# A change to a kernel

A Trainium2 kernel in raw Bass. Each change is traced through the code before it is run; then its result is given, and at the end why.

## The inputs

From the reference program:

~~~python
D_MODEL = 2048
BATCH = 1
SEQ = 256
DEPTH = 1
CHUNK = 64
PLE_DIM = 256
DN_HEADS = 16
DN_HEAD_DIM = 128
DN_WIDTH = DN_HEADS * DN_HEAD_DIM
SHORT_CONV = 4
CONV_CH = D_MODEL
CONV_KERNEL = 31
N_BRANCHES = 2
EPS = 1e-6
IN_SIZES = (3 * DN_WIDTH,
            DN_WIDTH,
            DN_HEADS,
            DN_HEADS,
            2 * CONV_CH,
            CONV_CH,
            N_BRANCHES * D_MODEL)
IN_COLS = sum(IN_SIZES)
N_HEADS = 16
QK_NOPE_DIM = 128
ROPE_DIM = 64
V_HEAD_DIM = 128
Q_LORA_RANK = 512
KV_LORA_RANK = 512
MLA_WIDTH = N_HEADS * V_HEAD_DIM
CONV_WIDTH = D_MODEL
CONV_K = 3
ROPE_THETA = 10000.0
RMS_EPS = 1e-6
BLOCK_Q = 128
IN_SPLIT = [
    Q_LORA_RANK,
    KV_LORA_RANK,
    ROPE_DIM,
    MLA_WIDTH,
    CONV_WIDTH,
    CONV_WIDTH,
    CONV_WIDTH,
    CONV_WIDTH,
    D_MODEL,
    D_MODEL,
]
IN_TOTAL = sum(IN_SPLIT)
_drawn_inputs = setup_inputs
def setup_inputs(seed=0):
    out = dict(first_inputs(seed))
    for name, value in second_inputs(seed + 1).items():
        if name != "x":
            out[name + "_2"] = value
    return out
def setup_inputs(seed=0):
    import zlib
    import numpy as np
    out = dict(_drawn_inputs(seed))
    spreads = {}
    factors = {'b_gate': 8.0,
     'b_dw': 2.892,
     'ln_b': 6.536,
     'pre_norm_g_2': 2.822,
     'q_a_norm_g_2': 8.0,
     'kv_a_norm_g_2': 8.0,
     'post_norm_g_2': 5.432}
    for name, (base, spread) in spreads.items():
        noise = np.random.default_rng([zlib.crc32(name.encode()), seed]).standard_normal(out[name].shape)
        drawn = base * np.exp(spread * noise) if base else spread * noise
        out[name] = __import__('jax').numpy.asarray(drawn.astype(out[name].dtype))
    for name, factor in factors.items():
        out[name] = (out[name] * factor).astype(out[name].dtype)
    return out
~~~

## The kernel

This version passes the check below. Parts that the changes do not touch are left out, as marked.

~~~python
from contextlib import ExitStack
import concourse.bass as bass
from concourse import mybir
ALU = mybir.AluOpType
ACT = mybir.ActivationFunctionType
AX = mybir.AxisListType
F32 = mybir.dt.float32
F32R = mybir.dt.float32r
I32 = mybir.dt.int32
P = 128
TOK = 256
TT = TOK // P
D = 2048
KT = D // P
NB = 512
NJ = D // NB
# ... lines 17 to 24 left out
EPS = 1e-6
ROW_BYTES = 512
OWN_BYTES = 49 * 1024
HEADS, DK = 16, 128
SEQ_CHUNK = 64
GH = 4
# ... lines 31 to 37 stand in the diff
C_QKV = 0
C_Z = 3 * D
C_BA = C_Z + D
# ... lines 41 to 79 left out
SLOT_GAINS, SLOT_SC = R_LNG // ROW_SLOT, R_SC // ROW_SLOT
N_GAINS = R_CW2 + 3 - R_LNG
SLOTS = SLOT_SC + 2
# ... lines 83 to 89 stand in the diff
class Phase:
    def __init__(self, k0, h0, b0, iters, halves, blocks):
        self.k0, self.h0, self.b0, self.iters = k0, h0, b0, iters
        self.kn, self.hn, self.bn = len(halves), sum(n for n, _ in halves), blocks
def plan():
# ... lines 95 to 119 left out
    for name, iters, chunks, blocks in order:
        phases[name] = Phase(k, len(halves), b, iters, chunks, blocks)
        for _ in range(iters):
            for n, size in chunks:
                halves += [(k, x, size) for x in range(n)]
# ... lines 125 to 130 stand in the diff
    def __init__(self, eng, sem):
        self.eng, self.sem, self.n = eng, sem, 0
    def inc(self, ins):
        ins.then_inc(self.sem, 1)
        self.n += 1
    def wait(self, lag=0):
        if self.n > lag:
            self.eng.wait_ge(self.sem, self.n - lag)
    def link(self, ins):
        self.inc(ins)
        self.wait()
    def step(self):
        self.eng.sem_inc(self.sem, 1)
        self.n += 1
        self.wait()
# ... lines 146 to 150 left out
def build_layer(nc, t, out):
# ... lines 152 to 154 left out
    def sem(name):
        if name not in sems:
            sems[name] = ctx.enter_context(nc.semaphore(name))
        return sems[name]
# ... lines 159 to 176 left out
    with ctx:
# ... lines 178 to 180 left out
        same = sb("same", [P, P])
# ... lines 182 to 189 left out
        neg_half = sb("neg_half", [P, 1])
# ... lines 191 to 209 left out
        with ExitStack() as st:
# ... lines 211 to 241 left out
            rows = s1("rows", [P, TOK])
            rdiag = s1("rdiag", [P, TT, P])
        with ExitStack() as st:
# ... lines 245 to 249 left out
            qtok, qd = s1("qtok", [P, TT, GH, DK]), s1("qd", [P, TT, GH, DK])
            ktok, kb = s1("ktok", [P, TT, GH, DK]), s1("kb", [P, TT, GH, DK])
            kbe, ke = s1("kbe", [P, TT, GH, DK]), s1("ke", [P, TT, GH, DK])
            vb = s1("vb", [P, TT, GH, DK])
            sz = s1("sz", [P, TT, GH, DK])
            wq4 = s1("wq4", [P, 3, GH, SHORT])
            dcol = s1("dcol", [P, 12, TT, GH])
            degl = s1("degl", [P, TT, 2, GH])
            assert nc.sbuf_base <= own_end, (nc.sbuf_base, own_end)
            s1("pad_to_delta2", [P, max(1, (own_end - nc.sbuf_base) // 4)])
# ... lines 260 to 266 stand in the diff
            gm, us, wT, otok, osq = xs, qd, kbT, qT, kT
        with ExitStack() as st:
            gy = sb("gy", [P, TT, D], F32, st)
# ... lines 270 to 315 left out
        X = ctx.enter_context(nc.psum_tensor("aux", [P, 4, NB], F32))
# ... lines 317 to 319 left out
        def used(ph, hl, i=0):
# ... lines 321 to 325 left out
        def _(sp):
# ... lines 327 to 342 left out
            def rows(src):
                return src.rearrange("r (k c) -> (r k) c", c=P)
            def place(r, n):
                slot, at = divmod(r * KT, P)
                return crow[at:at + n * KT, slot]
            for r, name in ((R_GPRE, "g_pre"), (R_LNG, "ln_g"), (R_LNB, "ln_b")):
                sp.dma_start(place(r, 1), rows(t[name])).then_inc(sem("gains_rows_landed"), 16)
            sp.dma_start(place(R_GPRE2, 1), rows(t["pre_norm_g_2"].rearrange("(a n) -> a n", a=1))).then_inc(sem("gains_rows_landed"), 16)
            sp.dma_start(place(R_CW2, TAPS2), rows(t["conv_w_2"])).then_inc(sem("gains_rows_landed"), 16)
# ... lines 352 to 355 left out
            sp.dma_start(place(R_BDW, 1), rows(t["b_dw"])).then_inc(sem("rows_landed"), 16)
# ... lines 357 to 410 left out
        def _(pool):
# ... lines 412 to 416 left out
            pool.sem_inc(sem("mask_ready"), 1)
            c.link(g.memset(neg_half[:], -0.5))
            def rsqrt(dst, src, scale, ready, value, post=None, half=None, square=None):
# ... lines 420 to 428 left out
                pool.sem_inc(sem("rstd_ready"), 1)
# ... lines 430 to 450 left out
            pool.sem_inc(sem("mask_ready"), 1)
# ... lines 452 to 469 left out
            c.wait()
            pool.sem_inc(sem("mask_ready"), 1)
# ... lines 472 to 493 left out
            def inverse_norm(i, dst, src, n, post):
                pool.wait_ge(sem("qk_square"), i * 2 + (n + 1))
                c.step()
                c.link(g.tensor_scalar(dcol[:, dst], dcol[:, src], 0.25, EPS, ALU.mult, ALU.add))
                c.link(g.tensor_tensor(dcol[:, dst], dcol[:, dst], neg_half[:, 0:1].to_broadcast([P, TT, GH]), ALU.pow))
                c.link(g.tensor_scalar(dcol[:, dst], dcol[:, dst], post, None, ALU.mult))
            def columns_q(i):
                heads = bass.ds(i * GH, GH)
                inverse_norm(i, 0, 8, 0, 0.5 * DK ** -0.5)
                c.link(g.tensor_copy(dcol[:, 1], egc[:, :, heads]))
                c.link(g.tensor_copy(dcol[:, 3], beta[:, :, heads]))
                c.link(g.tensor_tensor(dcol[:, 4], dcol[:, 3], egc[:, :, heads], ALU.mult))
                c.link(g.tensor_copy(dcol[:, 5], kend[:, :, heads]))
                c.link(g.tensor_copy(dcol[:, 6], hbeta[:, :, heads]))
                c.link(g.tensor_copy(dcol[:, 7], glog[:, :, heads]))
            def columns_k(i, first):
                heads = bass.ds(i * GH, GH)
                inverse_norm(i, 2, 9, 1, 0.5)
                if not first:
                    pool.wait_ge(sem("scan_ready"), i * SCAN)
# ... lines 514 to 524 stand in the diff
                for n, tile in ((0, oh), (1, ol)):
                    pool.dma_start(oT_dram[n, bass.ds(d, 1)].rearrange("a p n -> p (a n)"),
                                   tile[:].rearrange("p a b -> p (a b)")).then_inc(sem("oT_out"), 16)
                pool.wait_ge(sem("oT_out"), 32 * (d + 1))
            def reload(src, dst, ph, i, q):
                pool.wait_ge(w_used, used(ph, ph.hn - 7 + 2 * q, i))
                for n, r in enumerate(dst):
                    pool.dma_start(r[:, CT * q:CT * (q + 1), :].rearrange("p a b -> p (a b)"), src[n, q]).then_inc(sem(f"operand_landed{q}"), 16)
            ln_out(0)
            ln_out(1)
            columns_q(0)
            ln_out(2)
# ... lines 537 to 554 stand in the diff
                reload(uT_dram, (r1h, r1l), PH["QKVZ"], NJ - 1, q)
            delta_out(NJ - 2)
            reload(uT_dram, (r1h, r1l), PH["QKVZ"], NJ - 1, NJ - 1)
# ... lines 558 to 562 left out
            load_gate(1, 0, 0)
            pool.wait_ge(sem("k_scaled"), NJ)
            load_gate(1, 1, 1)
# ... lines 566 to 575 stand in the diff
            reload(oT_dram, (r1h, r1l), PH["YB"], 0, 3)
            pool.wait_ge(sem("gy_ready"), NJ)
            load_gate(0, 1, 1)
# ... lines 579 to 597 left out
            for at in (0, 2 * P):
                m = amask[:, at:at + P]
                c.link(g.affine_select(out=m, in_=m, compare_op=ALU.is_ge, fill=-1e30, base=0, pattern=[[-1, P]], channel_multiplier=1))
            pool.sem_inc(sem("mask_ready"), 1)
            rsqrt(stat[:, 48:50], stat[:, 44:46], 1.0 / LORA, acc_free[0], freed(PH["QA"], 0))
            rsqrt(stat[:, 50:52], stat[:, 46:48], 1.0 / LORA, acc_free[1], freed(PH["KVA"], 0))
            pool.sem_inc(sem("ost_free"), 1)
            pool.sem_inc(sem("ct_free"), 1)
            c.restart()
            with pool.Fori(0, NJ) as i:
# ... lines 608 to 611 left out
                pool.sem_inc(sem("ost_free"), 1)
# ... lines 613 to 618 left out
                pool.sem_inc(sem("ct_free"), 1)
# ... lines 620 to 632 left out
        def _(act):
            c = Chain(act, sem("act_order"))
            A = nc.scalar.activation
            def split(h, i=0, hn=0, kn=0):
# ... lines 637 to 641 left out
                nc.scalar.copy(w_hi[:, h % HL, 0:n], raw[:, k % RAW, x * HALF:x * HALF + n]).then_inc(hi_ready, 1)
            def ahead(ph, hl, i=0):
                split(ph.h0 + hl + LEAD, i, ph.hn, ph.kn)
            def sig(ins, name, value):
                ins.then_inc(sem(name), 1)
                act.wait_ge(sem(name), value)
# ... lines 648 to 650 left out
            def x_scaled(q):
                A(xt[:, 0, q * NB:(q + 1) * NB], xt[:, 0, q * NB:(q + 1) * NB], ACT.Copy, scale=stat[:, 2:3]).then_inc(sem("xn0_ready"), 1)
            def stationary_hi(dst, kt, bank, scale_col, tr_sem, tr_value, hi_sem, hi_value):
                act.wait_ge(tr_sem, tr_value)
                c.inc(A(dst[:, kt], X[:, bank, 0:TOK], ACT.Copy, scale=scale_col[0]))
                sig(A(dst[:, kt + 1], X[:, bank, TOK:2 * TOK], ACT.Copy, scale=scale_col[1]), hi_sem, hi_value)
# ... lines 657 to 668 left out
            def decays_softplus():
# ... lines 670 to 674 left out
                act.sem_inc(sem("table_ready"), 1)
            def decays_exp():
# ... lines 677 to 680 left out
                act.sem_inc(sem("table_ready"), 1)
            def decays_kend():
                act.wait_ge(sem("prep_ready"), PREP_KEND)
                c.link(A(kend[:], kend[:], ACT.Exp))
                act.sem_inc(sem("table_ready"), 1)
            def rope_sines():
# ... lines 687 to 689 left out
                act.sem_inc(sem("table_ready"), 1)
# ... lines 691 to 781 left out
            def own(ph, hl, i, first):
# ... lines 783 to 792 left out
                for n, (evac, _, pad, (_, conv_end), silu, back) in enumerate(OWN):
                    if hl == evac:
# ... lines 795 to 797 left out
                        for x in range(TT):
                            nc.scalar.copy(praw[:, x], acc[:, n % 2, x]).then_inc(acc_free[n % 2], 1)
                    if hl == pad:
# ... lines 801 to 804 left out
                        sig(nc.scalar.copy(cpad[:, 2:4, SHORT - 1:], X[:, b + 1].rearrange("p (a b) -> p a b", a=2)),
                            "cpad_ready", i * 3 + (n + 1))
                    if hl == silu:
# ... lines 808 to 810 left out
                        sig(A(cth[:].rearrange("p t n -> p (t n)"), cy[:].rearrange("p h n -> p (h n)"), ACT.Tanh, scale=0.5),
                            "cth_ready", i * 3 + (n + 1))
            def values(i):
                act.wait_ge(sem("tok_tr"), i * 3 + 3)
                act.wait_ge(sem("cols_ready"), i + 1)
                for x in range(TT):
                    for h in range(GH):
                        ins = A(vb[:, x, h], X[:, 2 + x, h * DK:(h + 1) * DK], ACT.Copy, scale=dcol[:, 6, x, h:h + 1])
# ... lines 819 to 823 left out
            def bank_copies(dst, banks, tr, dv, name, per=2, at=0):
                for x in range(TT):
                    act.wait_ge(sem(tr), dv(per, at + x + 1))
                    sig(nc.scalar.copy(dst[:, x].rearrange("p h d -> p (h d)"), X[:, banks[x]]), name, dv(per, at + x + 1))
            def delta(hl, dv):
                if hl == 1:
                    bank_copies(kT, (0, 1), "kT_tr", dv, "kT_ready")
                if hl == 2:
                    act.wait_ge(sem("decay_done"), dv(1, 1))
                    sig(A(decT[:].rearrange("p t h i -> p (t h i)"), X[:, 0], ACT.Exp), "decT_ready", dv(1, 1))
                if hl == 4:
                    bank_copies(qT, (0, 1), "qT_tr", dv, "qT_ready")
                if hl == 5:
                    act.wait_ge(sem("tinv_tr"), dv(1, 1))
                    sig(nc.scalar.copy(tinv[:].rearrange("p t h i -> p (t h i)"), X[:, 2]), "tinv_ready", dv(1, 1))
# ... lines 839 to 859 stand in the diff
                        sig(A(oh[:, 2 * q:2 * q + 2], X[:, q].rearrange("p (a b) -> p a b", a=2), ACT.Copy, scale=pc2[:, R2_DN:R2_DN + 1]),
                            "oT_hi", dv(2, q + 1))
            ph = PH["QKVZ"]
            def ln_value(q, n):
# ... lines 864 to 869 left out
                for a in (2 * n % CT, 2 * n % CT + 1):
                    kt = CT * q + a
                    if n < 2:
                        ins = A(lnsq[:, a], y[:, kt], ACT.Identity, scale=pc[:, kt, R_LNG:R_LNG + 1], bias=pc[:, kt, R_LNB:R_LNB + 1])
                    else:
                        ins = A(lnt[:, a], y[:, kt], ACT.Tanh, scale=lnh[:, kt, 0:1], bias=lnh[:, kt, 1:2])
                    ins.then_inc(sem("ln_value"), 1)
            def ln_square(q, tile):
# ... lines 878 to 880 left out
                sig(A(tile[:].rearrange("p a b -> p (a b)"), y[:, CT * q:CT * (q + 1)].rearrange("p a b -> p (a b)"), ACT.Square), "ln_sq", q + 1)
# ... lines 882 to 931 left out
            def evac_square(dst, ssq, scratch, ph, bl, i, scale=lambda x: 1.0):
# ... lines 933 to 936 left out
                for x in range(TT):
                    A(scratch(x), dst(x), ACT.Square, accum_out=ssq(x)).then_inc(acc_free[s], 1)
# ... lines 939 to 953 left out
            for hl in range(ph.hn):
                ahead(ph, hl)
                if hl % 2:
                    act.wait_ge(w_used, used(ph, hl))
                    for s in range(2):
                        for x in range(TT):
                            nc.scalar.copy(e[:, x, (hl - 1 + s) * NB:(hl + s) * NB], acc[:, s, x]).then_inc(acc_free[s], 1)
# ... lines 961 to 1021 left out
            def heads_evac(dst, bl, i, n=NB):
                act.wait_ge(w_used, used(ph, 2 * bl + 1, i))
                for x in range(TT):
                    nc.scalar.copy(dst(x), acc[:, bl % 2, x, 0:n]).then_inc(acc_free[bl % 2], 1)
# ... lines 1026 to 1029 left out
            with act.Fori(0, ph.iters) as i:
                for hl in range(ph.hn):
# ... lines 1032 to 1051 left out
                    if hl == 16:
                        act.wait_ge(w_used, used(ph, 15, i))
                        for x in range(TT):
                            A(cg[:, x], acc[:, 0, x], ACT.Copy, scale=rstd2(x)).then_inc(acc_free[0], 1)
# ... lines 1056 to 1110 left out
        def _(dve):
# ... lines 1112 to 1114 left out
            def sig(ins, name, value):
                ins.then_inc(sem(name), 1)
                dve.wait_ge(sem(name), value)
            def split(h, i=0, hn=0):
# ... lines 1119 to 1122 left out
                V.tensor_tensor(w_lo[:, h % HL, 0:n], raw[:, k % RAW, x * HALF:x * HALF + n],
                                w_hi[:, h % HL, 0:n].bitcast(F32), ALU.subtract).then_inc(lo_ready, 1)
# ... lines 1125 to 1130 left out
            th = lambda tile: tile[:].rearrange("p t h d -> p (t h) d")
            col = lambda k: dcol[:, k].rearrange("p t h -> p (t h)")
            flat = lambda tile: tile[:].rearrange("p a b -> p (a b)")
            banks = lambda b: X[:, b:b + 2].rearrange("p b (h d) -> p (b h) d", h=GH)
            chunks = lambda b: X[:, b].rearrange("p (m d) -> p m d", d=SEQ_CHUNK)
            def gated(dst, tanh, s, done, free):
                dve.wait_ge(w_used, done)
                for x in range(TT):
                    V.scalar_tensor_tensor(dst(x), tanh(x), 1.0, acc[:, s, x], ALU.add, ALU.mult).then_inc(acc_free[s], 1)
                dve.wait_ge(acc_free[s], free)
            dve.sem_inc(lo_ready, LO_CREDIT)
            c.inc(V.memset(upad[:, :, 0:TAPS - 1], 0.0))
            c.wait()
            dve.sem_inc(sem("conv_done"), 1)
# ... lines 1145 to 1153 left out
            dve.sem_inc(sem("prep_ready"), 1)
# ... lines 1155 to 1157 left out
            def rope_angles():
# ... lines 1159 to 1169 left out
                dve.sem_inc(sem("prep_ready"), 1)
# ... lines 1171 to 1175 left out
            def columns():
# ... lines 1177 to 1183 left out
                dve.sem_inc(sem("prep_ready"), 1)
# ... lines 1185 to 1205 left out
            def decays_in():
# ... lines 1207 to 1215 left out
                dve.sem_inc(sem("prep_ready"), 1)
            def decays_log():
# ... lines 1218 to 1222 left out
                dve.sem_inc(sem("prep_ready"), 1)
            def decays_end():
# ... lines 1225 to 1229 left out
                dve.sem_inc(sem("prep_ready"), 1)
# ... lines 1231 to 1235 left out
            def gate_bias(kind, ph, bl, i, value):
                dve.wait_ge(sem("bias_landed"), 32 * value)
                dve.wait_ge(w_used, used(ph, 8 * bl + 7, i))
                for x in range(TT):
                    V.tensor_tensor((gtA, gtB)[kind][:, x], acc[:, kind, x], bgt[:, kind, :], ALU.add).then_inc(acc_free[kind], 1)
            def tap(k, cur, src, w, out):
                c.wait(tap.apart - 1)
# ... lines 1243 to 1272 left out
            with dve.Fori(0, ph.iters) as i:
# ... lines 1274 to 1286 left out
                c.wait()
                dve.sem_inc(sem("conv_done"), 1)
# ... lines 1289 to 1313 left out
            def ln_centered(q):
                dve.wait_ge(sem("rows_ready"), 1)
                V.tensor_tensor(q4(y, q), q4(y, q), row4, ALU.subtract).then_inc(sem("ln_centered"), 1)
# ... lines 1317 to 1320 left out
            for hl in range(ph.hn):
# ... lines 1322 to 1325 left out
                if 16 + hl == 44:
                    c.wait()
                    dve.sem_inc(sem("conv_done"), 1)
# ... lines 1329 to 1333 left out
            def own(ph, hl, i):
# ... lines 1335 to 1337 left out
                for n, (_, _, _, (conv, conv_end), silu, back) in enumerate(OWN):
                    if hl == conv:
                        dve.wait_ge(sem("cpad_ready"), i * 3 + (n + 1))
                    if conv <= hl <= conv_end:
                        steps, m = [(k, h) for k in range(SHORT) for h in range(GH)], conv_end - conv + 1
                        for k, h in steps[16 * (hl - conv) // m:16 * (hl - conv + 1) // m]:
                            c.wait(GH - 1)
# ... lines 1345 to 1349 left out
                    if hl == conv_end:
                        c.wait()
                        dve.sem_inc(sem("conv4_done"), 1)
# ... lines 1353 to 1359 left out
                if hl == 31:
                    dve.wait_ge(sem("cols_ready"), i + 1)
                    c.link(V.tensor_tensor(th(ktok), th(ktok), over(col(2), DK), ALU.mult))
                    c.link(V.tensor_tensor(th(kb), th(ktok), over(col(3), DK), ALU.mult))
                    dve.sem_inc(sem("kb_ready"), 1)
            def z_silu(ph, i):
                dve.wait_ge(sem("tanh_ready"), i + (TANH_Z + 1))
                gated(lambda x: sz[:, x].rearrange("p h d -> p (h d)"), lambda x: cth[:, x], 1, used(ph, 31, i), freed(ph, 3, i))
            def delta(hl, dv):
                if hl == 0:
                    sig(V.tensor_tensor(th(gm), rep(tri_c[:], TC2), over(col(7), SEQ_CHUNK), ALU.mult), "gm_ready", dv(1, 1))
                if hl == 2:
                    c.link(V.tensor_tensor(th(qtok), th(qtok), over(col(0), DK), ALU.mult))
                    sig(V.tensor_tensor(th(qd), th(qtok), over(col(1), DK), ALU.mult), "q_scaled", dv(1, 1))
                if hl == 8:
                    c.inc(V.tensor_tensor(th(kbe), th(ktok), over(col(4), DK), ALU.mult))
                if hl == 10:
                    sig(V.tensor_tensor(th(ke), th(ktok), over(col(5), DK), ALU.mult), "k_scaled", dv(1, 1))
                    c.wait()
                if hl == 1:
                    dve.wait_ge(sem("kbT_tr"), dv(1, 1))
                    sig(V.tensor_copy(th(kbT), banks(2)), "kbT_ready", dv(1, 1))
                if hl == 3:
                    dve.wait_ge(sem("B_done"), dv(1, 1))
                    dve.wait_ge(sem("decT_ready"), dv(1, 1))
                    sig(V.tensor_tensor(th(bf), chunks(2), th(decT), ALU.mult), "bf_ready", dv(1, 1))
                    c.inc(V.tensor_tensor(th(decT), th(decT), rep(tri_c[:], TC2), ALU.mult))
                    c.link(V.tensor_tensor(th(xs), th(bf), rep(m1u[:], TC2), ALU.mult))
                    sig(V.tensor_tensor(th(uinv), rep(ident_c[:], TC2), th(xs), ALU.subtract), "uinv_ready", dv(1, 1))
                if hl == 4:
                    dve.wait_ge(sem("qdT_tr"), dv(1, 1))
                    sig(V.tensor_copy(th(qdT), banks(2)), "qdT_ready", dv(1, 1))
# ... lines 1392 to 1399 stand in the diff
                        sig(V.tensor_tensor(th(xs), chunks(0), rep(lvl[:, l, :], TC2), ALU.mult), "xs_ready", dv(LEVELS, l + 1))
                    if hl == 7 + 2 * l:
                        dve.wait_ge(sem("ly_done"), dv(LEVELS, l + 1))
                        if l < LEVELS - 1:
# ... lines 1404 to 1406 left out
                            c.inc(V.tensor_tensor(late(th(uinv)), late(th(uinv)), late(chunks(0)), ALU.subtract))
                            ins = V.tensor_tensor(early(th(tinv)), early(th(tinv)), early(chunks(2)), ALU.subtract)
                        else:
                            for r in CHUNK_ROWS:
                                ins = V.tensor_tensor(th(uwide)[r, :, r], th(uinv)[r], chunks(0)[r], ALU.subtract)
                                if r.start == 0:
# ... lines 1413 to 1442 stand in the diff
                        sig(V.scalar_tensor_tensor(ol[:, 2 * q:2 * q + 2], X[:, q].rearrange("p (a b) -> p a b", a=2), pc2[:, R2_DN:R2_DN + 1],
                                                   oh[:, 2 * q:2 * q + 2].bitcast(F32), ALU.mult, ALU.subtract), "oT_lo", dv(2, q + 1))
# ... lines 1445 to 1447 left out
            dve.sem_inc(sem("conv4_done"), 1)
            for hl in range(ph.hn):
# ... lines 1450 to 1459 left out
                if hl == 4:
# ... lines 1461 to 1463 left out
                    c.wait()
                    dve.sem_inc(sem("rdiag_ready"), 1)
                if hl in LN_NORM:
                    ln_norm(LN_NORM.index(hl))
                if hl in LN_SILU:
                    q = LN_SILU.index(hl)
                    dve.wait_ge(sem("ln_value"), 2 * CT * (q + 1))
                    sig(V.scalar_tensor_tensor(lnt[:], lnt[:], 1.0, lnsq[:], ALU.add, ALU.mult), "ln_silu", q + 1)
# ... lines 1472 to 1487 left out
            def branch_b(j):
# ... lines 1489 to 1491 left out
                dve.sem_inc(sem("gy_ready"), 1)
# ... lines 1493 to 1555 left out
            def ple(j):
                js = slice(j * NB, (j + 1) * NB)
                dve.wait_ge(sem("tanh_ready"), TANH_PLE + j + 1)
                for x in range(TT):
                    V.scalar_tensor_tensor(e[:, x, js], pth[:, x], 1.0, e[:, x, js], ALU.add, ALU.mult).then_inc(acc_free[j % 2], 1)
                dve.wait_ge(acc_free[j % 2], freed(ph, j))
                dve.sem_inc(sem("ple_gated"), 1)
# ... lines 1563 to 1613 left out
            for hl in range(PH["KVA"].hn):
# ... lines 1615 to 1625 left out
                if hl == 3:
# ... lines 1627 to 1630 left out
                    c.wait()
# ... lines 1632 to 1640 left out
            with dve.Fori(0, ph.iters) as i:
                for hl in range(ph.hn):
# ... lines 1643 to 1645 left out
                    if hl == 5:
# ... lines 1647 to 1651 left out
                        dve.sem_inc(sem("qr_ready"), 1)
# ... lines 1653 to 1675 left out
                    if hl in (27, 28):
                        dve.wait_ge(sem("u2_ready"), i + 1)
                        steps = [(k, a) for k in range(TAPS2) for a in range(CT)]
                        for k, a in steps[6 * (hl - 27):6 * (hl - 26)]:
                            c.wait(CT - 1)
# ... lines 1681 to 1692 left out
                c.wait()
# ... lines 1694 to 1696 left out
                dve.sem_inc(sem("c_ready"), 1)
# ... lines 1698 to 1763 left out
        def _(pe):
            T = nc.tensor
            r1, r2 = (r1h, r1l), (r2h, r2l)
            def gemm(ph, hl, i, ops, kt0, bl, start, stop, n=NB, off=0, kts=2):
# ... lines 1768 to 1772 left out
                for k in range(kts):
                    at = slice(k * NB + off, k * NB + off + n)
# ... lines 1775 to 1803 left out
            pe.sem_inc(w_used, HL)
# ... lines 1805 to 1807 left out
            T.transpose(X[:, 3, 0:n], crow[0:n, SLOT_GAINS], ident[0:n, 0:n]).then_inc(sem("rows_tr"), 1)
# ... lines 1809 to 1819 left out
            def rows_transposed():
# ... lines 1821 to 1825 left out
                T.transpose(X[:, 1, P:P + n], crow[0:n, SLOT_SC + 1], ident[0:n, 0:n]).then_inc(sem("rows_tr"), 1)
            def log_decays():
                pe.wait_ge(sem("mask_ready"), MASK_TRI)
                pe.wait_ge(sem("prep_ready"), PREP_GLOG)
                for x in range(TT):
                    T.matmul(X[:, 3, 64 + x * HEADS:64 + (x + 1) * HEADS], tri_incl[:], glog[:, x], start=True, stop=True)
                    T.matmul(X[:, 3, 96 + x * HEADS:96 + (x + 1) * HEADS], same[:], glog[:, x], start=True, stop=True)
                    for n in range(2):
                        at = 128 + (2 * x + n) * HEADS
# ... lines 1835 to 1873 left out
            for hl in range(ph.hn):
                model_half(ph, hl, 0, r1)
                if at_block(hl, 2) is not None:
                    z_transposed(at_block(hl, 2))
                if hl == LN_MEAN:
                    pe.wait_ge(sem("conv_done"), NJ + 1)
                    for kt in range(KT):
                        ins = T.matmul(X[:, 0, 0:TOK], ones_mean[:], y[:, kt], start=kt == 0, stop=kt == KT - 1)
                    ins.then_inc(sem("small_done"), 1)
            ph = PH["QKVZ"]
            def own(ph, hl, i):
# ... lines 1885 to 1892 stand in the diff
                        pf = cth[:].rearrange("p a b -> p (a b)")
                        for x in range(TT):
                            for h in range(GH):
                                ins = T.transpose(X[:, 2 + x, h * DK:(h + 1) * DK], pf[:, h * TOK + x * P:h * TOK + (x + 1) * P], ident[:])
                        ins.then_inc(sem("tok_tr"), 1)
            PAIRS = [(x, h) for x in range(TT) for h in range(GH)]
            def per_chunk(bank, lhsT, rhs):
                for m, (x, h) in enumerate(PAIRS):
                    for r in CHUNK_ROWS:
                        ins = T.matmul(X[r, bank, m * SEQ_CHUNK:(m + 1) * SEQ_CHUNK], lhsT(x, h, r), rhs(x, h, r), start=True, stop=True)
# ... lines 1903 to 1907 left out
            def per_head_tr(bank, src, name=None):
                for x, h in PAIRS:
                    ins = T.transpose(X[:, bank + x, h * P:(h + 1) * P], src[:, x, h], ident[:])
                    if name is not None and h == GH - 1:
                        ins.then_inc(sem(name), 1)
                return ins
            def delta(hl, dv, i=None):
# ... lines 1915 to 1919 left out
                if hl == 1:
                    pe.wait_ge(sem("kT_ready"), dv(2, 2))
                    pe.wait_ge(sem("gm_ready"), dv(1, 1))
                    T.matmul(X[:, 0], strict_lo[:], gm[:].rearrange("p t h i -> p (t h i)"), start=True, stop=True).then_inc(sem("decay_done"), 1)
# ... lines 1924 to 1935 left out
                    pe.wait_ge(sem("uinv_ready"), dv(1, 1))
                    pe.wait_ge(sem("qdT_ready"), dv(1, 1))
                    per_chunk(2, rows_of(uinv), lambda x, h, r: ident[r, r]).then_inc(sem("tinv_tr"), 1)
# ... lines 1939 to 1945 stand in the diff
                        per_chunk(0, rows_of(bf), rows_of(tinv)).then_inc(sem("lx_done"), 1)
                    if hl == 6 + 2 * l:
                        pe.wait_ge(sem("xs_ready"), dv(LEVELS, l + 1))
                        ins = per_chunk(0, rows_of(xs), rows_of(uinv))
                        if l < LEVELS - 1:
                            if hl == 10 and i is not None:
                                pe.wait_ge(sem("cpad_ready"), i * 3 + 1)
                            ins = per_chunk(2, rows_of(uinv), rows_of(xs))
                        ins.then_inc(sem("ly_done"), 1)
                if hl == 15:
                    pe.wait_ge(sem("inv_ready"), dv(LEVELS, LEVELS))
                    pe.wait_ge(sem("k_scaled"), dv(1, 1))
                    for x, h in PAIRS:
                        ins = T.matmul(X[:, x, h * P:(h + 1) * P], uwide[:, x, h], vb[:, x, h], start=True, stop=True)
                        if h == GH - 1:
                            ins.then_inc(sem("uw_done"), 1)
                    for x, h in PAIRS:
# ... lines 1963 to 1993 stand in the diff
                if hl == 2:
                    z_transposed(NJ - 1)
                if hl < 2:
                    for q, tile in ((2 * hl, lnsq), (2 * hl + 1, lnt)):
                        pe.wait_ge(sem("ln_sq"), q + 1)
                        for x in range(TT):
                            for a in range(CT):
                                ins = T.matmul(X[:, x, 0:1], tile[:, a, x * P:(x + 1) * P], ones_mean[:, 0:1],
                                               start=q == 0 and a == 0, stop=q == NJ - 1 and a == CT - 1)
                        ins.then_inc(sem("ln_sq_used"), 1)
                if hl == 4:
                    pe.wait_ge(sem("rdiag_ready"), 1)
                    for x in range(TT):
                        ins = T.matmul(X[:, 1, x * P:(x + 1) * P], ones_mean[:], rdiag[:, x], start=True, stop=True)
                    ins.then_inc(sem("small_done"), 1)
                own(ph, hl, 0)
            for i in range(1, NJ):
                dv = lambda per, n: (i - 1) * per + n
                for hl in range(ph.hn):
                    model_half(ph, hl, i, r1)
                    if hl == 9:
# ... lines 2015 to 2022 stand in the diff
            dv = lambda per, n: (NJ - 1) * per + n
            for hl in range(ph.hn):
# ... lines 2025 to 2032 left out
            for hl in range(ph.hn):
# ... lines 2034 to 2036 left out
                if at_block(hl, 1) is not None:
                    merged_tr(mtmp, at_block(hl, 1), OP_M)
            pe.wait_ge(sem("p_landed"), 16)
            for a in range(PLE // P):
                for x in range(TT):
                    ins = T.transpose(X[:, 2, a * TOK + x * P:a * TOK + (x + 1) * P], ptok[:, x, a * P:(a + 1) * P], ident[:])
# ... lines 2043 to 2107 left out
            with pe.Fori(0, ph.iters) as i:
                for hl in range(ph.hn):
                    if hl < 8:
                        bl, q = divmod(hl, 2)
                        wide = bl != 1
# ... lines 2113 to 2215 left out
~~~

## The check

Each version is built for the chip and then run in the instruction-level simulator with its race detector on. The run must end, and the outputs must be finite and agree with the reference within bounds. A version can fail by a data race, a semaphore race, a deadlock, NaN or inf, wrong values, a read of memory that it has not written, or a refusal by the build. The simulator fills memory that was never written with NaN and refuses most reads of bytes that still belong to an earlier tile.

## Change 1, to the kernel above

~~~diff
--- before.py
+++ after.py
@@ -31,7 +31,8 @@
 TAPS = 31
 LEVELS = 5
 NCH = TOK // SEQ_CHUNK
-SCAN = 2 * (NCH - 1)
+STEPS = NCH + 1
+SCAN = 2 * (STEPS - 1)
 CHUNK_ROWS = [slice(c * SEQ_CHUNK, (c + 1) * SEQ_CHUNK) for c in range(TOK // 2 // SEQ_CHUNK)]
 SHORT = 4
 PLE = 256
@@ -83,7 +84,7 @@
 AT_ROWS2 = N_ROWS % ROW_SLOT * KT
 R2_QA, R2_KV, R2_DN, N_ROWS2 = 0, 4, 8, 9
 OWN = ((8, 9, 10, (11, 14), 15, 16), (16, 18, 19, (20, 22), 23, 24), (24, 25, 26, (27, 29), 30, 31))
-OWN_BANKS = (2, 2, 0)
+OWN_BANKS = (2, 2, 2)
 LN_MEAN = 29
 LN_NORM = (6, 7, 8, 9)
 LN_VALUE, LN_SILU, LN_SPLIT = (7, 12, 17, 22), (11, 16, 21, 26), (13, 18, 23, 28)
@@ -125,6 +126,9 @@
                 k += 1
             b += blocks
     return phases, halves
+def scan_step(s):
+    return [(heads, n, n // 2, slice(n % 2 * SEQ_CHUNK, (n % 2 + 1) * SEQ_CHUNK))
+            for heads, n in ((range(0, GH // 2), s), (range(GH // 2, GH), s - 1)) if 0 <= n < NCH]
 def at_block(hl, lag):
     return (hl - lag) // 8 - 1 if hl >= 8 + lag and (hl - lag) % 8 == 0 else None
 class Chain:
@@ -260,7 +264,7 @@
             kT, kbT = s1("kT", [P, TT, GH, P]), s1("kbT", [P, TT, GH, P])
             qT, qdT = s1("qT", [P, TT, GH, P]), s1("qdT", [P, TT, GH, P])
             decT, xs, bf, uinv, tinv = [s1(n, [P, TT, GH, SEQ_CHUNK]) for n in ("decT", "xs", "bf", "uinv", "tinv")]
-            qkT = s1("qkT", [P, TT, GH, P])
+            qkT = s1("qkT", [P, TT, GH, SEQ_CHUNK])
             uwide = s1("uwide", [P, TT, GH, P])
             state = s1("state", [P, GH, DK])
             oh, ol = s1("oh", [P, GH, TOK], F32R), s1("ol", [P, GH, TOK], F32R)
@@ -514,11 +518,11 @@
                     c.step()
                 c.link(g.tensor_copy(degl[:], egl[:, :, :, heads]))
                 pool.sem_inc(sem("cols_ready"), 1)
-            def delta_norm(d):
-                pool.wait_ge(sem("o_square"), d + 1)
+            def delta_norm(d, x):
+                pool.wait_ge(sem("o_square"), d * TT + (x + 1))
                 c.step()
-                c.link(g.tensor_scalar(dcol[:, 10], dcol[:, 11], 1.0 / DK, EPS, ALU.mult, ALU.add))
-                c.link(g.tensor_tensor(dcol[:, 10], dcol[:, 10], neg_half[:, 0:1].to_broadcast([P, TT, GH]), ALU.pow))
+                c.link(g.tensor_scalar(dcol[:, 10, x], dcol[:, 11, x], 1.0 / DK, EPS, ALU.mult, ALU.add))
+                c.link(g.tensor_tensor(dcol[:, 10, x], dcol[:, 10, x], neg_half[:, 0:1].to_broadcast([P, GH]), ALU.pow))
                 pool.sem_inc(sem("o_rstd"), 1)
             def delta_out(d):
                 pool.wait_ge(sem("oT_lo"), 2 * (d + 1))
@@ -537,18 +541,19 @@
             ln_out(3)
             columns_k(0, True)
             pool.wait_ge(sem("uT_out"), 32 * NJ)
-            c.inc(g.memset(qkT[:], 0.0))
             c.link(g.memset(uwide[:], 0.0))
             pool.sem_inc(sem("zeros_ready"), 1)
             c.restart()
             with pool.Fori(1, NJ - 1) as i:
                 columns_q(i)
-                delta_norm(i - 1)
+                delta_norm(i - 1, 0)
+                delta_norm(i - 1, 1)
                 columns_k(i, False)
                 delta_out(i - 1)
                 c.restart()
             columns_q(NJ - 1)
-            delta_norm(NJ - 2)
+            delta_norm(NJ - 2, 0)
+            delta_norm(NJ - 2, 1)
             columns_k(NJ - 1, False)
             pool.wait_ge(sem("uT_out"), 32 * NJ)
             for q in range(NJ - 1):
@@ -566,10 +571,11 @@
             for j in range(2, NJ):
                 pool.wait_ge(sem("gy_ready"), j - 1)
                 load_gate(1, j, j % 2)
+            delta_norm(NJ - 1, 0)
             pool.wait_ge(sem("gy_ready"), NJ - 1)
             load_gate(0, 0, 0)
             reload(oT_dram, (r1h, r1l), PH["YB"], 0, 0)
-            delta_norm(3)
+            delta_norm(NJ - 1, 1)
             reload(oT_dram, (r1h, r1l), PH["YB"], 0, 1)
             reload(oT_dram, (r1h, r1l), PH["YB"], 0, 2)
             delta_out(3)
@@ -839,21 +845,27 @@
                 if hl == 16:
                     bank_copies(us, (0, 1), "uw_done", dv, "uw_ready", 4)
                     bank_copies(wT, (2, 3), "uw_done", dv, "uw_ready", 4, 2)
-                if hl in (18, 20, 22, 24):
+                if hl in range(18, 18 + 2 * STEPS, 2):
                     n = (hl - 18) // 2
-                    x, rows = n // 2, slice(n % 2 * SEQ_CHUNK, (n % 2 + 1) * SEQ_CHUNK)
-                    act.wait_ge(sem("o_done"), dv(4, n + 1))
-                    sig(nc.scalar.copy(otok[rows, x].rearrange("p h d -> p (h d)"), X[rows, 1]), "o_ready", dv(4, n + 1))
-                if hl == 25:
-                    sig(A(osq[:].rearrange("p t h d -> p (t h d)"), otok[:].rearrange("p t h d -> p (t h d)"), ACT.Square), "o_sq", dv(2, 1))
-                if hl == 27:
-                    act.wait_ge(sem("o_rstd"), dv(1, 1))
-                    for x in range(TT):
+                    act.wait_ge(sem("o_done"), dv(STEPS, n + 1))
+                    parts = scan_step(n)
+                    for heads, _, x, rows in parts:
+                        hs = slice(heads[0], heads[-1] + 1)
+                        ins = nc.scalar.copy(otok[rows, x, hs].rearrange("p h d -> p (h d)"), X[rows, 1, heads[0] * DK:(heads[-1] + 1) * DK])
+                        if heads is not parts[-1][0]:
+                            c.inc(ins)
+                    sig(ins, "o_ready", dv(STEPS, n + 1))
+                    c.wait()
+                for x in range(TT):
+                    if hl == 22 + 4 * x:
+                        sig(A(osq[:, x].rearrange("p h d -> p (h d)"), otok[:, x].rearrange("p h d -> p (h d)"), ACT.Square), "o_sq", dv(2 * TT, 2 * x + 1))
+                    if hl == 24 + 4 * x:
+                        act.wait_ge(sem("o_rstd"), dv(TT, x + 1))
                         for h in range(GH):
                             ins = A(otok[:, x, h], otok[:, x, h], ACT.Copy, scale=dcol[:, 10, x, h:h + 1])
-                            if (x, h) != (TT - 1, GH - 1):
+                            if h < GH - 1:
                                 c.inc(ins)
-                    sig(ins, "o_sq", dv(2, 2))
+                        sig(ins, "o_sq", dv(2 * TT, 2 * x + 2))
                 if hl == 30:
                     act.wait_ge(sem("oT_tr"), dv(1, 1))
                     for q in range(2):
@@ -1392,8 +1404,7 @@
                 if hl == 5:
                     dve.wait_ge(sem("qk_done"), dv(1, 1))
                     dve.wait_ge(sem("zeros_ready"), 1)
-                    for n, r in enumerate(CHUNK_ROWS):
-                        sig(V.tensor_tensor(th(qkT)[r, :, r], chunks(0)[r], th(decT)[r], ALU.mult), "qkT_ready", dv(2, n + 1))
+                    sig(V.tensor_tensor(th(qkT), chunks(0), th(decT), ALU.mult), "qkT_ready", dv(1, 1))
                 for l in range(LEVELS):
                     if hl == 6 + 2 * l:
                         dve.wait_ge(sem("lx_done"), dv(LEVELS, l + 1))
@@ -1413,30 +1424,34 @@
                                     c.inc(ins)
                         sig(ins, "inv_ready", dv(LEVELS, l + 1))
                         c.wait()
-                for n in range(NCH):
-                    x, rows = n // 2, slice(n % 2 * SEQ_CHUNK, (n % 2 + 1) * SEQ_CHUNK)
+                for n in range(STEPS):
+                    wide = lambda heads: slice(heads[0] * DK, (heads[-1] + 1) * DK)
                     if hl == 17 + 2 * n and n:
                         dve.wait_ge(sem("scan_done"), dv(SCAN, 2 * n))
-                        v = us[rows, x].rearrange("p h d -> p (h d)")
-                        sig(V.tensor_tensor(v, v, X[rows, 0], ALU.subtract), "scan_ready", dv(SCAN, 2 * n))
-                    if hl == 18 + 2 * n and n < NCH - 1:
+                        for heads, at, x, rows in scan_step(n):
+                            if at:
+                                v = us[rows, x, heads[0]:heads[-1] + 1].rearrange("p h d -> p (h d)")
+                                c.inc(V.tensor_tensor(v, v, X[rows, 0, wide(heads)], ALU.subtract))
+                        c.wait()
+                        dve.sem_inc(sem("scan_ready"), 1)
+                    if hl == 18 + 2 * n and n < STEPS - 1:
                         dve.wait_ge(sem("scan_done"), dv(SCAN, 2 * n + 1))
-                        if n == 0:
-                            sig(V.tensor_copy(state[:].rearrange("p h d -> p (h d)"), X[:, 0]), "scan_ready", dv(SCAN, 1))
-                        else:
-                            for h in range(GH):
-                                ins = V.scalar_tensor_tensor(state[:, h], state[:, h], degl[:, x, n % 2, h:h + 1],
-                                                             X[:, 0, h * DK:(h + 1) * DK], ALU.mult, ALU.add)
-                                if h < GH - 1:
-                                    c.inc(ins)
-                            sig(ins, "scan_ready", dv(SCAN, 2 * n + 1))
-                            c.wait()
-                if hl == 25:
-                    dve.wait_ge(sem("o_sq"), dv(2, 1))
-                    sig(V.tensor_reduce(col(11), th(osq), AX.X, ALU.add), "o_square", dv(1, 1))
-                if hl == 28:
-                    dve.wait_ge(sem("o_sq"), dv(2, 2))
-                    sig(V.tensor_tensor(th(otok), th(otok), th(sz), ALU.mult), "o_gated", dv(1, 1))
+                        for heads, at, x, rows in scan_step(n):
+                            if at == 0:
+                                c.inc(V.tensor_copy(state[:, heads[0]:heads[-1] + 1].rearrange("p h d -> p (h d)"), X[:, 0, wide(heads)]))
+                            elif at < NCH - 1:
+                                for h in heads:
+                                    c.inc(V.scalar_tensor_tensor(state[:, h], state[:, h], degl[:, x, at % 2, h:h + 1],
+                                                                 X[:, 0, h * DK:(h + 1) * DK], ALU.mult, ALU.add))
+                        c.wait()
+                        dve.sem_inc(sem("scan_ready"), 1)
+                for x in range(TT):
+                    if hl == 23 + 4 * x:
+                        dve.wait_ge(sem("o_sq"), dv(2 * TT, 2 * x + 1))
+                        sig(V.tensor_reduce(dcol[:, 11, x], osq[:, x], AX.X, ALU.add), "o_square", dv(TT, x + 1))
+                    if hl == 25 + 3 * x:
+                        dve.wait_ge(sem("o_sq"), dv(2 * TT, 2 * x + 2))
+                        sig(V.tensor_tensor(otok[:, x], otok[:, x], sz[:, x], ALU.mult), "o_gated", dv(TT, x + 1))
                 if hl == 31:
                     for q in range(2):
                         dve.wait_ge(sem("oT_hi"), dv(2, q + 1))
@@ -1885,8 +1900,8 @@
                 for n, (_, to_channels, _, _, _, back) in enumerate(OWN):
                     if hl == to_channels:
                         pe.wait_ge(acc_free[n % 2], freed(ph, n, i))
-                        if n == 1:
-                            pe.wait_ge(sem("tok_ready"), i * 2 + 1)
+                        if n:
+                            pe.wait_ge(sem("tok_ready"), i * 2 + n)
                         channels_first(cols(praw), OWN_BANKS[n]).then_inc(sem("ch_tr"), 1)
                     if hl == back:
                         pe.wait_ge(sem("s_ready"), i * 3 + (n + 1))
@@ -1939,7 +1954,7 @@
                 for l in range(LEVELS):
                     if hl == 5 + 2 * l:
                         if l == 0:
-                            pe.wait_ge(sem("qkT_ready"), dv(2, 2))
+                            pe.wait_ge(sem("qkT_ready"), dv(1, 1))
                             pe.wait_ge(sem("tinv_ready"), dv(1, 1))
                         else:
                             pe.wait_ge(sem("inv_ready"), dv(LEVELS, l))
@@ -1963,31 +1978,35 @@
                         ins = T.matmul(X[:, 2 + x, h * P:(h + 1) * P], kbe[:, x, h], uwide[:, x, h], start=True, stop=True)
                         if h == GH - 1:
                             ins.then_inc(sem("uw_done"), 1)
-                for n in range(NCH):
-                    x, rows = n // 2, slice(n % 2 * SEQ_CHUNK, (n % 2 + 1) * SEQ_CHUNK)
-                    hs = [slice(h * DK, (h + 1) * DK) for h in range(GH)]
+                hs = [slice(h * DK, (h + 1) * DK) for h in range(GH)]
+                def by_turns(parts):
+                    return [(parts_[0][m], parts_[1:]) for m in range(GH // 2) for parts_ in parts]
+                for n in range(STEPS):
                     if hl == 16 + 2 * n and n:
                         pe.wait_ge(sem("scan_ready"), dv(SCAN, 2 * n - 1))
-                        for h in range(GH):
-                            ins = T.matmul(X[:, 0, hs[h]], wT[:, x, h], state[:, h], start=True, stop=True)
+                        for h, (at, x, rows) in by_turns(scan_step(n)):
+                            if at:
+                                ins = T.matmul(X[rows, 0, hs[h]], wT[:, x, h, rows], state[:, h], start=True, stop=True)
                         ins.then_inc(sem("scan_done"), 1)
                     if hl == 17 + 2 * n:
                         if n == 0:
                             pe.wait_ge(sem("uw_ready"), dv(4, 4))
                         else:
                             pe.wait_ge(sem("scan_ready"), dv(SCAN, 2 * n))
-                            pe.wait_ge(sem("o_ready"), dv(NCH, n))
-                        for h in range(GH):
-                            if n:
-                                T.matmul(X[:, 1, hs[h]], qdT[:, x, h], state[:, h], start=True, stop=False)
-                            ins = T.matmul(X[:, 1, hs[h]], qkT[:, x, h], us[:, x, h], start=n == 0, stop=True)
+                            pe.wait_ge(sem("o_ready"), dv(STEPS, n))
+                        for h, (at, x, rows) in by_turns(scan_step(n)):
+                            if at:
+                                T.matmul(X[rows, 1, hs[h]], qdT[:, x, h, rows], state[:, h], start=h % 2 == 0, stop=False)
+                        if n < STEPS - 1:
+                            for h, (at, x, rows) in by_turns(scan_step(n)):
+                                if at < NCH - 1:
+                                    ins = T.matmul(X[:, 0, hs[h]], ke[rows, x, h], us[rows, x, h], start=True, stop=True)
+                            ins.then_inc(sem("scan_done"), 1)
+                        for h, (at, x, rows) in by_turns(scan_step(n)):
+                            ins = T.matmul(X[rows, 1, hs[h]], qkT[rows, x, h], us[rows, x, h], start=at == 0 and h % 2 == 0, stop=h % 2 == 1)
                         ins.then_inc(sem("o_done"), 1)
-                        if n < NCH - 1:
-                            for h in range(GH):
-                                ins = T.matmul(X[:, 0, hs[h]], ke[rows, x, h], us[rows, x, h], start=True, stop=True)
-                            ins.then_inc(sem("scan_done"), 1)
                 if hl == 29:
-                    pe.wait_ge(sem("o_gated"), dv(1, 1))
+                    pe.wait_ge(sem("o_gated"), dv(TT, TT))
                     channels_first(lambda x, a: otok[:, x, a], 0).then_inc(sem("oT_tr"), 1)
             for hl in range(ph.hn):
                 model_half(ph, hl, 0, r1)
@@ -2015,8 +2034,6 @@
                         pe.wait_ge(sem("inv_ready"), dv(LEVELS, 2))
                     if hl == 16:
                         pe.wait_ge(sem("uw_ready"), dv(4, 4))
-                    if hl == 25:
-                        pe.wait_ge(sem("o_ready"), dv(NCH, NCH))
                     own(ph, hl, i)
                     delta(hl, dv, i)
             ph = PH["YB"]
~~~

### Trace

1. Hunks in order.
 - `STEPS = 5`, `SCAN = 8`.
 - `OWN_BANKS` third entry moves from 0 to 2.
 - `scan_step(s)` staggers heads 0-1 at chunk s and heads 2-3 at chunk s-1.
 - `qkT` shrinks to 64 columns.
 - Pool `delta_norm` works per x, loses the `qkT` memset, and is called twice per group.
 - ACT: `otok` copies from bank 1, `osq` and scaling per x.
 - DVE: one `qkT` product, new `us`/`state` updates (bank 0), per-x reduce and gate.
 - PE own: `tok_ready` wait for n=2.
 - PE delta: `qkT_ready` value, scan matmuls in `by_turns` order, `o_gated` value.
 - The PE wait on `o_ready` at hl 25 is removed.

2. `scan_step` by hand. s=0: heads 0-1, n=0, rows 0:64. s=1: heads 0-1 n=1 rows 64:128, heads 2-3 n=0 rows 0:64. s=2: heads 0-1 n=2 rows 0:64, heads 2-3 n=1 rows 64:128. s=4: heads 2-3 only, n=3, rows 64:128. Every head meets chunks 0 to 3 once. Whenever both parts are present, their rows have opposite parity.

3. Do the scan counts match? PE increments `scan_done` at hl 17 (1), 18 (2), 19 (3), up to 23 (7) and 24 (8). At n=4 `if n < STEPS - 1` skips the state matmul, so there are 8 per group. DVE waits for 2n at hl 17+2n and 2n+1 at 18+2n. Its `scan_ready` sequence is 1 at hl 18, 2 at 19, up to 8 at 25. PE waits for 2n-1 and 2n. Pool's `i * SCAN` is 8i. All agree, and each `sem_inc` follows `c.wait()`, so the vector writes have ended.

4. Is `state` overwritten while `qdT` matmuls read it? The order at hl 17+2n is `qdT`, then `ke` with `scan_done`, then `qkT`. The Trainium skill states that matmuls complete in program order, so `scan_done` covers the `qdT` reads; `qkT` does not read `state`. That closes it.

5. Are the accumulate bits right in bank 1? At s=2 the order is head 0 (`start=True`, rows 0:64), head 2 (`True`, rows 64:128), head 1 (`False`), head 3 (`False`). Each start clears only its two quadrants. Heads 1 and 3 find clear bits and overwrite; `qkT` then adds. At s=1 heads 2-3 have `at == 0`: head 2 starts in rows 0:64, head 3 overwrites, while heads 0-1 accumulate in rows 64:128. No start comes between the halves of a sum. At s=0 the bank is free by `uw_ready` value 4.

6. `qkT`: `chunks(0)` and `decT` both have eight 64-column blocks, so the product fills the whole tile; the diagonal memset is no longer needed. The operand `qkT[rows, x, h]` is 64 by 64 and shares its start partition with `us[rows, x, h]`. `wT[:, x, h, rows]` and `qdT[:, x, h, rows]` take token columns. Legal, and written before use.

7. Output side. ACT copies step n at hl 18+2n. For x=0 the last copy is heads 2-3 chunk 1 at n=2, hl 22, ahead of the square at hl 22 with `c.wait()` between. For x=1 it is n=4 at hl 26, ahead of that square. `o_sq` reaches 1, 2, 3, 4 at hl 22, 24, 26, 28; DVE waits at 23, 25, 27, 28. `o_rstd` values 1 and 2 are awaited at hl 24 and 28. `o_ready` rises 5 per group, and PE's bank 1 rewrite waits for n. Consistent.

8. Could Pool's order lock ACT? In the loop `columns_q` needs only the first norm, and `columns_k` follows both `delta_norm` calls; its consumer on DVE is at hl 31. For the last group, `delta_norm(NJ - 1, 0)` needs only `gy_ready` 2 before it, and x=1 stands where the old call stood, with ACT needing it one half later. The exact half of `gy_ready` lies in lines left out; no printed cycle appears.

9. Third own part in banks 2 and 3. PE waits `tok_ready` at i*2+2 at hl 25 before overwriting the token transposes from hl 24. The line incrementing it is left out. The scan no longer shares its banks 0/1 with this part, which accounts for the removed wait. At hl 29 `channels_first(..., 0)` waits for both `o_gated`; DVE's last bank 0 read precedes those in order, and bank 1's last copy precedes `o_sq`. Closed.

10. The state products: `T.matmul(X[:, 0, hs[h]], ke[rows, x, h], us[rows, x, h], start=True, stop=True)`. K is 64, so the row tile is given by `rows`; the output is all 128 partitions of bank 0. At s=1 `by_turns` gives head 0 from rows 64:128, head 2 from rows 0:64, head 1 from 64:128, head 3 from 0:64. Does anything separate neighbours? No wait stands between them, nor a full-array matmul.

11. The Trainium skill states that different row tiles may not access one PSUM bank at the same time, that software must keep them apart, and that such writes from different row tiles of one tiling mode into one bank × quadrant raise a collision even with 128-column footprints (four or more). It also says matmuls in distinct row groups run concurrently. Heads 0 and 2 write different columns but the same bank 0 and all four quadrants. The former loop used one `rows` for all heads of a step, with semaphore waits between steps, so no two row tiles met. At s=1 and s=2 both pairs now alternate; at s=0 and s=3 a single part is present.

12. Compare the other mixed uses. The `qkT` outputs are `X[rows, 1, ...]`, so opposite row tiles land in different quadrants. `wT` and `qdT` have K=128. `per_chunk` likewise pairs row and column halves. Only the `ke` products break the pattern.

13. Forecast: semaphore values, written bits and liveness close, apart from left-out lines. The remaining fault is the unordered `ke` writes from two row tiles to bank 0, met first in the first group at s=1, hl 19. A PSUM bank conflict is expected; the doubt is whether the detector treats queue order on one engine as sufficient.

Verdict before the run: it fails with a data race (chance of passing: 42 in 100).

### Result

The version failed with a data race.

~~~text
PsumBankConflict: PSUM bank conflict (core 0): PE WRITE(aux) and the earlier PE WRITE(aux) both use PSUM bank 4, partitions 0-31, and nothing orders them: the earlier instruction is PE instruction #3157 and engine PE is only synchronized with PE instructions through #3142. PSUM collision: two Tensor Engine matmuls from different row tiles (stationary operands at SBUF partitions 64 and 0, tiling mode 64x128) write the same PSUM bank quadrant (partitions 0-127 and 0-127) without ordering. The PE array runs different row tiles of one tiling mode concurrently; on trn2 this is NRT error 1004 (PSUM_COLLISION) at 4 or more fp32 columns per matmul and silently wrong sums at 1-2 columns.
Prior Instruction I-10214 :  PE Matmult out=[dt.float32@aux_set:[[2048, 128], [1, 128]]] in=[dt.float32@qd_set+65536:[[1024, 64], [1, 128]], dt.float32@ke_set+65536:[[1024, 64], [1, 128]]] start_tensor_calc=True stop_tensor_calc=True tile_size=(64, 128) tile_position=(64, 0) 
Current Instruction I-10215 :  PE Matmult out=[dt.float32@aux_set+256:[[2048, 128], [1, 128]]] in=[dt.float32@qd_set+256:[[1024, 64], [1, 128]], dt.float32@ke_set+256:[[1024, 64], [1, 128]]] start_tensor_calc=True stop_tensor_calc=True tile_size=(64, 128) tile_position=(0, 0) 
~~~

## Trying a fix

Steps 10 and 11 found this. PE #3157, I-10214, is head 0's `ke` product from partitions 64-127; I-10215 is head 2's from 0-63, at `aux_set+256`. Both write bank 4, `X` bank 0, all quadrants, while PE is synchronized only through #3142. One part must complete before the other issues.

~~~diff
--- before.py
+++ after.py
@@ -1999,7 +1999,11 @@
                                 T.matmul(X[rows, 1, hs[h]], qdT[:, x, h, rows], state[:, h], start=h % 2 == 0, stop=False)
                         if n < STEPS - 1:
-                            for h, (at, x, rows) in by_turns(scan_step(n)):
-                                if at < NCH - 1:
+                            parts = [part for part in scan_step(n) if part[1] < NCH - 1]
+                            for heads, at, x, rows in parts:
+                                for h in heads:
                                     ins = T.matmul(X[:, 0, hs[h]], ke[rows, x, h], us[rows, x, h], start=True, stop=True)
+                                if heads is not parts[-1][0]:
+                                    ins.then_inc(sem("state_part"), 1)
+                                    pe.wait_ge(sem("state_part"), dv(2, n))
                             ins.then_inc(sem("scan_done"), 1)
                         for h, (at, x, rows) in by_turns(scan_step(n)):
~~~

Two parts meet only at n=1 and n=2, so `state_part` rises twice per group and `dv(2, n)` matches. Each wait separates the row tiles; `scan_done` and `scan_ready` separate steps. The last product still raises `scan_done`, so its count stays. The `qkT` pairs use different quadrants and need nothing. One more semaphore is used. The main risk is a second fault behind the first, in left-out lines or in the simulator's handling of the interleaved sums. Chance of passing: 77 in 100.

The patched version passed the check.

The run passed, so ordering the two groups of `ke` products is enough for the check; it was not run on a chip. The patch cures the fault: `state_part` waits for one row tile before the other. It gives up the `by_turns` order and the overlap of those products. No other printed place needs mending.

## Why change 1 failed

The deciding rule is in the message and the Trainium skill's PSUM page: different row tiles of one tiling mode may not write one bank × quadrant unordered. Before the change, one `rows` served all heads of a step, and `scan_ready` waits stood between steps.

A chip would be affected too: the message gives error 1004 at four or more fp32 columns, and each of these matmuls has 128 (not run on a chip).

The trace in hindsight. Step 11 decided it, with the row tiles laid out in step 10.

Two slips. Step 8, "needs only `gy_ready` 2 before it": `pool.wait_ge(sem("k_scaled"), NJ)` also precedes that call, with NJ = 4. Step 11, "at s=0 and s=3 a single part is present": `scan_step(3)` returns two parts, heads 0-1 at chunk 3 and heads 2-3 at chunk 2; `at < NCH - 1` drops the first, leaving one set of `ke` products.

Step 13's doubt is settled: queue order on PE does not satisfy the detector across row tiles of one tiling mode that write one bank × quadrant. Steps 8 and 9 rested partly on left-out lines (`gy_ready` timing, the `tok_ready` increment); the patched version leaves those places as they were and passed.

To carry over. When a change interleaves matmuls that formerly shared one partition slice, list each one's stationary start partition and its output bank × quadrants. Matmuls from different row tiles of one tiling mode, adjacent or not, need separate quadrants, separate banks, or a wait or an explicit drain between them, even with disjoint columns.
